# A change to a kernel

A Trainium2 kernel in raw Bass. Each change is traced through the code before it is run; then its result is given, and at the end why.

## The inputs

From the reference program:

~~~python
D_MODEL = 1024
BATCH = 1
SEQ = 512
DEPTH = 1
DEC_BATCH = 8
DEC_SEQ = 4
PAST_LEN = 256
PAGE_SIZE = 128
GDN_HEADS = 8
GDN_HEAD_DIM = 64
GDN_WIDTH = GDN_HEADS * GDN_HEAD_DIM
CONV_WIDTH = 4
CONV_DIM = 3 * GDN_WIDTH
GDN_CHUNK = 64
FOX_HEADS = 8
FOX_HEAD_DIM = 64
FOX_WIDTH = FOX_HEADS * FOX_HEAD_DIM
Q_BLOCK = 128
N_EXPERTS = 64
N_GROUPS = 8
TOPK_GROUPS = 4
TOP_K = 8
EXPERT_FF = 256
SHARED_FF = 256
ROUTED_SCALE = 2.5
DEEPNORM_ALPHA = (2.0 * DEPTH) ** 0.25
DEEPNORM_BETA = (8.0 * DEPTH) ** -0.25
LN_EPS = 1e-5
RMS_EPS = 1e-6
IN_SIZES = (CONV_DIM, GDN_WIDTH, GDN_HEADS, GDN_HEADS, FOX_WIDTH, FOX_WIDTH, FOX_WIDTH, FOX_HEADS, D_MODEL, D_MODEL)
N_IN = sum(IN_SIZES)
kernel_name = 'hybrid_gdn_fox_moe_deepnorm_adaln_step'
~~~

The reference program's inputs, by name, type and shape:

~~~text
x_prompt: float32 [1, 512, 1024]
x_sample: float32 [8, 4, 1024]
c_prompt: float32 [1, 1024]
c_sample: float32 [8, 1024]
cache_k: float32 [1, 20, 128, 8, 64]
cache_v: float32 [1, 20, 128, 8, 64]
cache_logf: float32 [1, 20, 128, 8]
state_ssm: float32 [1, 8, 8, 64, 64]
state_conv: float32 [1, 8, 3, 1536]
page_table: int32 [8, 2]
w_ada: float32 [1, 1024, 6144]
b_ada: float32 [1, 6144]
w_in: float32 [1, 1024, 5656]
conv_w: float32 [1, 4, 1536]
gdn_a_log: float32 [1, 8]
gdn_dt_bias: float32 [1, 8]
gdn_norm_g: float32 [1, 64]
fox_f_bias: float32 [1, 8]
w_branch_a: float32 [1, 512, 1024]
w_branch_b: float32 [1, 512, 1024]
w_out: float32 [1, 1024, 1024]
ln1_g: float32 [1, 1024]
ln1_b: float32 [1, 1024]
w_router: float32 [1, 1024, 64]
router_bias: float32 [1, 64]
w_gate: float32 [1, 64, 1024, 256]
w_up: float32 [1, 64, 1024, 256]
w_down: float32 [1, 64, 256, 1024]
ws_gate: float32 [1, 1024, 256]
ws_up: float32 [1, 1024, 256]
ws_down: float32 [1, 256, 1024]
ln2_g: float32 [1, 1024]
ln2_b: float32 [1, 1024]
~~~

## The kernel

This version passes the check below. Parts that the changes do not touch are left out, as marked.

~~~python
import numpy as np
import concourse.bass as bass
from concourse import mybir
F32 = mybir.dt.float32
I32 = mybir.dt.int32
U32 = mybir.dt.uint32
ALU = mybir.AluOpType
ACT = mybir.ActivationFunctionType
AX = mybir.AxisListType
P = 128
D = 1024
KD = D // P
SEQ = 512
DB, DS = 8, 4
NS_TOK = DB * DS
PT = SEQ // P
NT = PT + 1
TOK = SEQ + NS_TOK
HALF = TOK // 2
TOKS = [P] * PT + [NS_TOK]
H, HD = 8, 64
W = H * HD
CW = W // P
CONV, CT = 4, 3 * W // P
E, GRP, TOPG, TOPK = 64, 8, 4, 8
# ... lines 26 to 29 left out
SCALE = HD ** -0.5
# ... lines 31 to 38 left out
LC = 768
# ... lines 40 to 45 left out
UNITS, LOADS = [], []
def segments(size, *loads_rows):
    owner = [load for load, rows in loads_rows for _ in range(rows // size)]
    return [(slice(size * i, size * i + size), load) for i, load in enumerate(owner)]
# ... lines 50 to 74 left out
class Tick:
    live = []
    def __init__(self, nc, name):
        self.sem, self.n = nc.alloc_semaphore(name), 0
        Tick.live.append(self)
    def inc(self, ins, by=1):
        ins.then_inc(self.sem, by)
        self.n += by
        return self.n
# ... lines 84 to 87 left out
def build(nc, A, O):
    Tick.live.clear()
    sb = nc.alloc_sbuf_tensor("arena", [P, 53200], F32)
    bank = [nc.alloc_psum_tensor(f"bank{i}", [P, 512], F32) for i in range(8)]
# ... lines 92 to 107 left out
    def done(tick, ins):
        nc.vector.wait_ge(tick.sem, tick.inc(ins))
# ... lines 110 to 128 left out
    E8 = const(H, P, p=H)
    E8_all = at(c - H * P, H, P)
    E8_odd = E8_all[64:64 + H]
# ... lines 132 to 138 left out
    bias24, nega, normg = const(24), const(H), const(HD)
    sm, beta, gdec, logf = const(NT, 24), const(NT, H), const(NT, H), const(NT, H)
    nF = const(TOK, p=H)
    nF_all = at(c - TOK, TOK)
    nF_odd = nF_all[64:64 + H]
# ... lines 144 to 203 left out
    def modulate(dve, g):
        step = chained(dve, vch)
        for kk in range(4 * g, 4 * g + 4):
            run = hT[:, kk, 0:SEQ]
            step(nc.vector.tensor_scalar(run, run, modT[:, KD + kk, 0:1], modT[:, kk, 0:1], ALU.mult, ALU.add))
        seqs = hT[:, 4 * g:4 * g + 4, SEQ:TOK].rearrange("p k (b t) -> p k b t", b=DB)
        by = lambda k0: modT[:, k0 + 4 * g:k0 + 4 * g + 4, 1:DB + 1].unsqueeze(3).to_broadcast([P, 4, DB, DS])
        step(nc.vector.tensor_tensor(seqs, seqs, by(KD), ALU.mult))
        done(hT_done, nc.vector.tensor_tensor(seqs, seqs, by(0), ALU.add))
    def mod_product(pe, i, out):
        w = arrived(pe, i)
        for k in range(KD):
            q = slice(QUAD * (k % 4), QUAD * (k % 4) + QUAD)
            mm = nc.tensor.matmul(out[q, :], cT[:, k, :], w[:, k, :], start=k < 4, stop=k >= 4)
        return mm
    with nc.Block() as block:
        @block.gpsimd
        def _(pool):
# ... lines 222 to 245 left out
            step(pool.memset(nF_all, 0.0))
            step(pool.memset(E8_all, 0.0))
            for one_of in (E8, E8_odd):
# ... lines 249 to 260 left out
        def _(act):
# ... lines 262 to 267 left out
            for t in range(NT):
                n = TOKS[t]
                for half in range(2):
                    act.wait_ge(xT_mm.sem, 2 * t + half + 1)
                    src = bank[4 + (2 * t + half) % 4][:, 0:4 * n].rearrange("p (k n) -> p k n", k=4)
                    xT_sb.inc(nc.scalar.copy(hT[:, 4 * half:4 * half + 4, t * P:t * P + n], src))
# ... lines 274 to 277 left out
            small.inc(act.dma_start(normg, A["gdn_norm_g"].broadcast_to([P, HD])), 16)
# ... lines 279 to 281 left out
        def _(pe):
# ... lines 283 to 291 left out
            def modT_product(i):
                pe.wait_ge(mod_sb.sem, i + 1)
                for k in range(4):
                    cols = slice(512 * MOD_ORDER[i] + P * k, 512 * MOD_ORDER[i] + P * k + P)
# ... lines 296 to 366 left out
    QUARTERS = [(slice(QUAD * q, QUAD * q + QUAD), slice(P * q, P * q + P)) for q in range(4)]
    def sample_major(out, lhs, w):
        for k in range(KD):
            for rows, cols in QUARTERS:
                mm = nc.tensor.matmul(out[rows, 0:P], lhs[:, k, SEQ:TOK], w[:, k, cols], start=k == 0, stop=k == KD - 1)
# ... lines 372 to 377 left out
    def keep_warm(out, n):
        for _ in range(n):
            nc.tensor.matmul(out, ident, ident, start=True, stop=True)
    with nc.Block() as block:
        @block.tensor
        def _(pe):
# ... lines 384 to 404 left out
            def values(t):
                pe.wait_ge(fk_sb.sem, t // 2 + 1)
                fv_mm.inc(token_major(bank[t].ap(), t, hT, w, slice(0, W)) if t < PT else sample_major(bank[t], hT, w))
            def gates(t):
                pe.wait_ge(fk_sb.sem, CW)
                sm_mm.inc(token_major(bank[7][0:TOKS[t], 24 * t:24 * t + 24], t, hT, w24, slice(0, 24)))
# ... lines 411 to 440 left out
            keep_warm(bank[7][:, P:2 * P], 7)
# ... lines 442 to 447 left out
        def _(act):
# ... lines 449 to 453 left out
            def take_values(t):
                act.wait_ge(fv_mm.sem, t + 1)
                for rows, cols in QUARTERS if t == PT else [(slice(0, P), slice(0, W))]:
                    ins = nc.scalar.copy(v_tm[0:TOKS[t], t, cols], bank[t][rows, 0:cols.stop - cols.start])
# ... lines 458 to 470 left out
            step(nc.scalar.mul(nF[:, 0:SEQ], bank[5][0:H, :], -1.0))
            step(nc.scalar.mul(nF_odd[:, 0:SEQ], bank[5][0:H, :], -1.0))
            nF_sb.inc(nc.scalar.mul(nF[:, SEQ:TOK], bank[6][0:H, 0:NS_TOK], -1.0))
        @block.vector
        def _(dve):
# ... lines 476 to 485 left out
            step(nc.vector.tensor_tensor(sm[:, 0:PT, :], src, b24(P).to_broadcast([P, PT, 24]), ALU.add))
# ... lines 487 to 492 left out
            lf_done.inc(nc.vector.scalar_tensor_tensor(logf, sm[:, :, 16:24], 0.0, spt[:, 2, :, 16:24], ALU.min, ALU.subtract))
            step(nc.vector.scalar_tensor_tensor(gdec, sm[:, :, 8:16], 0.0, spt[:, 2, :, 8:16], ALU.max, ALU.add))
            step(nc.vector.scalar_tensor_tensor(gdec, gdec, -1.0, nega.unsqueeze(1).to_broadcast([P, NT, H]), ALU.mult, ALU.mult))
# ... lines 496 to 510 left out
    PRE = CONV - 1 + SEQ
# ... lines 512 to 514 left out
    post, post_s = [at(X0 + 10616, SEQ), at(X0 + 4096, SEQ)], at(7680, CT, NS_TOK)
# ... lines 516 to 559 left out
    def gate_z(pe, t, part, ring):
# ... lines 561 to 566 left out
        for k in range(2 * part, 2 * part + 2):
            for rows, cols in QUARTERS if t == PT else [(slice(0, P), slice(0, W))]:
# ... lines 569 to 584 left out
    def conv_in(act, m, half):
        run, seqs = windows(pre[m % 2])
        src = filled(act, ("in", m, half))
        if half == 0:
            if m >= 2:
                act.wait_ge(conv_sum.sem, m - 1)
            read(("in", m, 0), nc.scalar.copy(run[:, CONV - 1:CONV - 1 + HALF], src[:, 0:HALF]))
            return
        step = chained(act, ach)
        step(nc.scalar.copy(run[:, CONV - 1 + HALF:PRE], src[:, 0:SEQ - HALF]))
        step(nc.scalar.copy(seqs[:, :, 0:CONV - 1], histT[:, m, 0:NH].rearrange("p (b i) -> p b i", b=DB)))
        read(("in", m, 1), nc.scalar.copy(seqs[:, :, CONV - 1:], src[:, SEQ - HALF:HALF].rearrange("p (b t) -> p b t", b=DB)))
# ... lines 597 to 600 left out
    def conv_tanh(act, m):
# ... lines 602 to 604 left out
        ach.inc(nc.scalar.activation(conv_e[:, 0:SEQ], post[m % 2], ACT.Tanh))
        conv_th.inc(nc.scalar.activation(conv_e[:, SEQ:TOK], post_s[:, m, :], ACT.Tanh))
    def conv_gate(dve, m):
        step = chained(dve, vch)
        dve.wait_ge(conv_th.sem, m + 1)
        step(nc.vector.scalar_tensor_tensor(post[m % 2], conv_e[:, 0:SEQ], 1.0, post[m % 2], ALU.add, ALU.mult))
        done(conv_act, nc.vector.scalar_tensor_tensor(post_s[:, m, :], conv_e[:, SEQ:TOK], 1.0, post_s[:, m, :], ALU.add, ALU.mult))
    def conv_part(dve, m, i):
        step = chained(dve, vch)
# ... lines 614 to 616 left out
        if i == 0:
# ... lines 618 to 622 left out
            step(nc.vector.tensor_copy(cnew[:, m, 0:CONV - 1], run[:, SEQ:PRE]))
            step(nc.vector.tensor_copy(cnew[:, m, CONV - 1:].rearrange("p (b i) -> p b i", b=DB), seqs[:, :, DS:]))
            step(nc.vector.tensor_scalar(out, run[:, 0:SEQ], wi, None, ALU.mult))
            step(nc.vector.tensor_scalar(outs, seqs[:, :, 0:DS], wi, None, ALU.mult))
        else:
            step(nc.vector.scalar_tensor_tensor(out, run[:, i:i + SEQ], wi, out, ALU.mult, ALU.add))
# ... lines 629 to 641 left out
    with nc.Block() as block:
        @block.tensor
        def _(pe):
            def scores(j):
# ... lines 646 to 648 left out
                n, low, high = P * (t + 1), slice(0, HD), slice(HD, P)
# ... lines 650 to 652 left out
                nc.tensor.matmul(odd, E8_all[high, h + 1, :], nF_all[high, 0:n], start=True, stop=False)
                s_mm.inc(nc.tensor.matmul(even, E8_all[low, h, :], nF_all[low, 0:n], start=False, stop=True))
# ... lines 655 to 677 left out
            for j, (t, h) in enumerate(JOBS):
# ... lines 679 to 689 left out
                for s in range(t + 1):
                    mm = nc.tensor.matmul(bank[4][:, h * HD:(h + 1) * HD], probT[j % 2][:, s, :],
                                          v_tm[:, s, h * HD:(h + 1) * HD], start=s == 0, stop=s == t)
# ... lines 693 to 695 left out
            keep_warm(bank[0][:, 0:P], 4)
            out_transposes(PT - 1)
            keep_warm(bank[0][:, 0:P], 6)
# ... lines 699 to 720 left out
        def _(dve):
            step = chained(dve, vch)
            def normalise(t):
# ... lines 724 to 726 left out
                cols = slice(H * t, H * t + H)
                step(nc.vector.reciprocal(rinv[:, cols], rsum[:, cols]))
                src = bank[4].ap().rearrange("p (h d) -> p h d", h=H)
                o_norm.inc(nc.vector.tensor_tensor(o_rows.rearrange("p (h d) -> p h d", h=H), src,
                                                   rinv[:, cols].unsqueeze(2).to_broadcast([P, H, HD]), ALU.mult))
# ... lines 732 to 753 left out
        def _(act):
            def take_oT(t):
                src = filled(act, ("oT", t))
                read(("oT", t), nc.scalar.copy(oTb[:, :, t * P:(t + 1) * P], src.ap().rearrange("p (c n) -> p c n", c=CW)))
# ... lines 758 to 767 left out
            read("history", nc.scalar.copy(histT, src[:, 0:CT * (NH + CONV)].rearrange("p (m n) -> p m n", m=CT)))
# ... lines 769 to 771 left out
            for j, (t, h) in enumerate(JOBS):
# ... lines 773 to 778 left out
                pT_sb.inc(nc.scalar.copy(probT[j % 2][:, 0:t + 1, :].rearrange("p s n -> p (s n)"), bank[2 + j % 2][:, 0:n]))
# ... lines 780 to 789 left out
        def _(pool):
# ... lines 791 to 794 left out
            for cc in range(CW):
                for par in range(2):
                    r = slice(HD * par, HD * par + HD)
                    dst = QB[r].rearrange("p (b c t) h -> p b c t h", b=DB, c=CW)[:, :, cc, :, 2 * cc + par]
                    step(nc.gpsimd.tensor_copy(dst, fq[r, cc, SEQ:TOK].rearrange("p (b t) -> p b t", b=DB)))
# ... lines 800 to 816 left out
    with nc.Block() as block:
        @block.tensor
        def _(pe):
# ... lines 820 to 830 left out
            def score(b):
# ... lines 832 to 856 left out
                for cc in range(CW):
                    nc.tensor.matmul(new, q(cc), fk[:, cc, SEQ:TOK], start=cc == 0, stop=False)
                ss_mm.inc(nc.tensor.matmul(new, EH, nF[:, SEQ:TOK], start=False, stop=True))
# ... lines 860 to 902 left out
        def _(act):
            def take(b):
# ... lines 905 to 907 left out
                for i in range(2):
                    ins = nc.scalar.copy(kT[b % 2][:, 2 * i:2 * i + 2, :], bank[i].ap().rearrange("p (c n) -> p c n", c=2))
                    kT_sb.inc(ins) if i else ach.inc(ins)
            def take_z(t):
                n, src = TOKS[t], filled(act, ("z", t))
                for rows, cols in QUARTERS if t == PT else [(slice(0, P), slice(0, W))]:
# ... lines 914 to 931 left out
            st_sb.inc(nc.scalar.copy(oTb[:, :, SEQ:TOK], bank[4][:, 352:352 + CW * NS_TOK].rearrange("p (c n) -> p c n", c=CW)))
        @block.vector
        def _(dve):
# ... lines 935 to 947 left out
            def back(b):
# ... lines 949 to 956 left out
                so_sb.inc(nc.vector.tensor_tensor(om.rearrange("p (h d) -> p h d", h=H), bank[5][0:NS_TOK, :].rearrange(
                    "p (h d) -> p h d", h=H), MB.unsqueeze(2).to_broadcast([NS_TOK, H, HD]), ALU.mult))
# ... lines 959 to 982 left out
    GT = nF[:, 0:SEQ]
# ... lines 984 to 986 left out
    g_mm, g_sb, g_exp = Tick(nc, "decay_sums"), Tick(nc, "decay_sums_copied"), Tick(nc, "decays_done")
    ab_done = Tick(nc, "sample_gates_done")
    scr = nc.dram_tensor("sample_rows", (DB, H, DS, 3, HD), F32).ap()
    scr_ab = nc.dram_tensor("sample_gates", (DB, H, DS, 2), F32).ap()
    scr_o = nc.dram_tensor("sample_out", (DB, H, DS, HD), F32).ap()
# ... lines 992 to 1014 left out
    def later_piece(pe, p):
# ... lines 1016 to 1034 left out
        if kind == "raw":
            for k in range(KD):
                q = slice(QUAD * (k % 4), QUAD * (k % 4) + QUAD)
# ... lines 1038 to 1047 left out
    def later_pieces(pe, place, count):
        for p in PIECES[next_piece[0]:next_piece[0] + count]:
            later_piece(pe, p)
        next_piece[0] += count
        ends[place] = sum(q[0] != "gate" or q[4] == 1 for q in PIECES[0:next_piece[0]])
    def later_out(act, place):
        while fill_rd.n < ends[place]:
# ... lines 1055 to 1058 left out
            if p[0] == "raw":
                if p[1]:
                    act.wait_ge(fill_mm.sem, GROUP_OF[("rows", p[1] - 1)] + 1)
                fill_rd.inc(nc.scalar.copy(raw, src.ap()))
            elif p[0] == "rows":
# ... lines 1064 to 1066 left out
                fill_rd.inc(nc.scalar.copy(mrow, src[:, 0:P]))
# ... lines 1068 to 1070 left out
            else:
# ... lines 1072 to 1075 left out
                fill_rd.inc(nc.scalar.copy(stage[j % 2][:, half * HALF:(half + 1) * HALF], src[:, 0:HALF]))
# ... lines 1077 to 1079 left out
    with nc.Block() as block:
        @block.tensor
        def _(pe):
# ... lines 1083 to 1091 left out
            g_mm.inc(mm)
# ... lines 1093 to 1096 left out
            later_pieces(pe, "squares", 6)
            later_pieces(pe, "norms", 6)
        @block.vector
        def _(dve):
            step = chained(dve, vch)
            for t in range(NT):
                x = qkv_tm[:, t, 0:2 * W]
                step(nc.vector.tensor_tensor(tmp1, x, x, ALU.mult))
                step(nc.vector.tensor_reduce(ss[:, t, :], tmp1.rearrange("p (h d) -> p h d", d=HD), AX.X, ALU.add))
            done(sq_sum, nc.vector.tensor_scalar(ss, ss, RMS_EPS, None, ALU.add))
            dve.wait_ge(g_mm.sem, 1)
            step(nc.vector.tensor_copy(G, bank[0][:, 0:32].rearrange("p (t h) -> p t h", t=PT)))
            step(nc.vector.tensor_scalar(negG, G, -1.0, None, ALU.mult))
            step(nc.vector.tensor_copy(gs[:, 3], bank[2][:, 0:32].rearrange("p (t h) -> p t h", t=PT)))
            step(nc.vector.tensor_copy(GT, bank[1][0:H, :]))
            done(g_sb, nc.vector.tensor_tensor(kdf, bank[0][:, 32:64].rearrange("p (t h) -> p t h", t=PT), G, ALU.subtract))
            dve.wait_ge(sq_root.sem, 1)
            step(nc.vector.reciprocal(ss, ss))
            step(nc.vector.tensor_scalar(ss[:, :, 0:H], ss[:, :, 0:H], HD ** -0.5, None, ALU.mult))
            for t in reversed(range(NT)):
                x = qkv_tm[:, t, 0:2 * W].rearrange("p (h d) -> p h d", d=HD)
                step(nc.vector.tensor_tensor(x, x, ss[:, t, :].unsqueeze(2).to_broadcast([P, 2 * H, HD]), ALU.mult))
        @block.scalar
        def _(act):
            step = chained(act, ach)
            step(nc.scalar.copy(ab[:, :, 0], beta[0:NS_TOK, PT, :]))
            ab_done.inc(nc.scalar.activation(ab[:, :, 1], gdec[0:NS_TOK, PT, :], ACT.Exp))
            act.wait_ge(cn_mm.sem, 1)
# ... lines 1125 to 1130 stand in the diff
            g_exp.inc(nc.scalar.activation(gs[:, 2:4], gs[:, 2:4], ACT.Exp))
            act.wait_ge(sq_sum.sem, 1)
            sq_root.inc(nc.scalar.activation(ss, ss, ACT.Sqrt))
            later_out(act, "norms")
        @block.sync
        def _(sp):
            load_later(sp, 1)
            sp.wait_ge(fill_mm.sem, slab_end[1])
            load_later(sp, 2)
            sp.wait_ge(ab_done.sem, 1)
            for b in range(DB):
                rows_out.inc(sp.dma_start(scr_ab[b].rearrange("h t c -> t h c"), ab[DS * b:DS * b + DS]), 16)
            sp.wait_ge(cn_sb.sem, 3)
            n = CONV - 1
            stored.inc(sp.dma_start(A["conv_prompt"][0, 0], cnew_rows[0:n, :]), 16)
            stored.inc(sp.dma_start(A["conv_sample"][0].rearrange("b i c -> (b i) c"), cnew_rows[n:n + NH, :]), 16)
            sp.wait_ge(stored.sem, stored.n)
    trT = at(X0 + 9472, 4, CW, P)
    gqT_of = [trT[:, 3], gqT_odd]
    rows_of = [at(T1 + 6912, 4, W), at(T1 + 9472, 4, W)]
    kd_of = [at(T2, W), at(T1 + 8960, W)]
    dec_of = [at(T2 + 512, H, P), at(T2 + 1536, H, P)]
    Lm_of = [at(T2 + 2560, H, P), at(X0 + 4096, H, P)]
    Tm, Um, LT = (at(T2 + 3584 + 1024 * i, H, P) for i in range(3))
    P1 = LT
    NB = P // 16
    i16, x16, p16 = (at(a, 8, 16) for a in (i16_at, x16_at, p16_at))
    n16_d = nc.dram_tensor("key_blocks", (NB, H, 16, 16), F32).ap()
    x16_d = nc.dram_tensor("key_block_inverses", (NB, H, 2, 8, 16), F32).ap()
    S = at(T2 + 6656, CW, HD)
    u = at(T2 + 6912, W)
    sS, stmp = at(T1, HD, 32), at(T1 + 2048, HD, 32)
    sx = at(X0 + 13696, DS, 3, HD)
    sab, snab = at(X0 + 13696 + 768, DS, 2), at(X0 + 13696 + 776, DS)
    sv, so, skv = at(X0 + 13696 + 784, DS, 32), at(X0 + 13696 + 912, DS, 32), at(X0 + 13696 + 1040, 32)
    in_load, s_zero = Tick(nc, "sample_state_loaded"), Tick(nc, "state_zeroed")
    r_done, tr_mm, tr_sb, kk_mm, dec_sub, dec_exp, lt_done = (Tick(nc, n) for n in (
        "scaled_rows", "gdn_T_in_psum", "gdn_T_copied", "kk_product", "decay_diffs", "decay_matrix", "LT_done"))
    lm_done, p1_mm, p1_sb, q_mm, u_sb, t_mm, t_sb = (Tick(nc, n) for n in (
        "level_blocks_copied", "LT_product", "LT_product_copied", "TLT_product", "inverse_updated", "inverse_T", "inverse_T_copied"))
    w_mm, w1_sb, w2_sb, un_mm, un_sb, od_mm, st_sb2, o_sb = (Tick(nc, n) for n in (
        "w_products", "w1_copied", "w2_copied", "state_read", "u_done", "o_product", "state_updated", "o_copied"))
    state_out, so_back = Tick(nc, "sample_state_stored"), Tick(nc, "sample_out_moved")
    i16_made, lm_zero, by_in = Tick(nc, "block_identity_made"), Tick(nc, "level_blocks_zeroed"), Tick(nc, "scales_in_psum")
    n16_out, n16_in, x16_done, x16_out, um_in = (Tick(nc, n) for n in (
# ... lines 1176 to 1181 stand in the diff
        @block.tensor
        def _(pe):
            col = lambda h: slice((h % 4) * P, (h % 4 + 1) * P)
            part_of = lambda h: slice(HD * (h % 2), HD * (h % 2) + HD)
            half_of = lambda h: slice(HD * (h // 2), HD * (h // 2) + HD)
            def keys_and_decays(t):
                rows4 = rows_of[t % 2]
                pe.wait_ge(r_done.sem, 3 * t + 2)
                srcs = [qkv_tm[:, t, W:2 * W], rows4[:, 0], qkv_tm[:, t, 0:W], rows4[:, 1]]
                for i, s in enumerate(srcs):
                    if t and i == 2:
                        pe.wait_ge(u_sb.sem, 4 * t)
                    for cc in range(CW):
                        mm = nc.tensor.transpose(bank[i][:, cc * P:(cc + 1) * P], s[:, cc * P:(cc + 1) * P], ident)
# ... lines 1196 to 1203 stand in the diff
                    r = part_of(h)
# ... lines 1205 to 1211 stand in the diff
                if t:
                    pe.wait_ge(o_sb.sem, t)
                for hb in range(2):
                    for h in range(4 * hb, 4 * hb + 4):
                        mm = nc.tensor.transpose(bank[hb][:, col(h)], Um[:, h, :], ident)
                    t_mm.inc(mm)
                for l in range(NL):
                    k = 2 * (NL * t + l)
                    pe.wait_ge(lm_done.sem, t + 1)
                    for hb in range(2):
                        pe.wait_ge(t_sb.sem, k + hb + 1)
                        for h in range(4 * hb, 4 * hb + 4):
                            mm = nc.tensor.matmul(bank[hb][:, col(h)], Lm_of[l][:, h, :], Tm[:, h, :], start=True, stop=True)
                        p1_mm.inc(mm)
                    for hb in range(2):
                        pe.wait_ge(p1_sb.sem, k + hb + 1)
                        for h in range(4 * hb, 4 * hb + 4):
                            mm = nc.tensor.matmul(bank[2 + hb][:, col(h)], P1[:, h, :], Um[:, h, :], start=True, stop=True)
                        q_mm.inc(mm)
                    if l == 0:
                        later_pieces(pe, (t, "level"), 1)
                        for hb in range(2):
                            pe.wait_ge(u_sb.sem, k + hb + 1)
                            for h in range(4 * hb, 4 * hb + 4):
                                mm = nc.tensor.transpose(bank[hb][:, col(h)], Um[:, h, :], ident)
                            t_mm.inc(mm)
            def weighted_rows(t):
# ... lines 1239 to 1241 left out
                    pe.wait_ge(lt_done.sem, t + 2)
                for h in range(H):
                    nc.tensor.matmul(bank[4][:, HD * h:HD * h + HD], Um[:, h, :], rows4[:, 3, HD * h:HD * h + HD], start=True, stop=True)
                for h in range(H):
                    mm = nc.tensor.matmul(bank[5][part_of(h), (h // 2) * P:(h // 2 + 1) * P], rows4[:, 2, HD * h:HD * h + HD], Um[:, h, :],
                                          start=True, stop=True)
                w_mm.inc(mm)
                later_pieces(pe, (t, "w"), 1)
                pe.wait_ge(w1_sb.sem, t + 1)
                pe.wait_ge(w2_sb.sem, t + 1)
            def states(t, ch):
                nw2T, kd, dec, gqT = rows_of[t % 2][:, 1].rearrange("p (c n) -> p c n", c=CW), kd_of[t % 2], dec_of[t % 2], gqT_of[t % 2]
                n = 2 * t + ch
                pe.wait_ge(st_sb2.sem, n) if n else pe.wait_ge(s_zero.sem, 1)
                k = slice(64 * ch, 64 * ch + 64)
                for h in range(H):
                    r = part_of(h)
                    mm = nc.tensor.matmul(bank[3 * (h % 2)][k, half_of(h)], nw2T[r, h // 2, k], S[r, h // 2, :], start=True, stop=True)
                un_mm.inc(mm)
                later_pieces(pe, (t, "state", ch), 1)
                pe.wait_ge(un_sb.sem, 2 * n + 2)
                for h in range(H):
                    c64, r = slice(HD * h, HD * h + HD), part_of(h)
                    nc.tensor.matmul(bank[1 + 3 * (h % 2)][k, half_of(h)], gqT[r, h // 2, k], S[r, h // 2, :], start=True, stop=True)
                    nc.tensor.matmul(bank[5][k, c64], dec[k, h, k], u[k, c64], start=True, stop=True)
                    mm = nc.tensor.matmul(bank[2][r, (h // 2) * HD:(h // 2 + 1) * HD], kd[k, c64], u[k, c64], start=True, stop=True)
                od_mm.inc(mm)
            later_pieces(pe, "state before", 2)
            keys_and_decays(0)
            for t in range(PT):
                levels(t)
                if t + 1 < PT:
# ... lines 1274 to 1280 stand in the diff
        @block.vector
        def _(dve):
            step = chained(dve, vch)
            hd = lambda v: v.rearrange("p (h d) -> p h d", h=H)
            wide = lambda v: v.unsqueeze(2).to_broadcast([P, H, HD])
            def scaled_rows(t, i):
                q, k, v = (hd(qkv_tm[:, t, W * j:W * j + W]) for j in range(3))
                r4 = rows_of[t % 2]
                if i == 0 and t:
                    dve.wait_ge(by_in.sem, t)
                    if t >= 2:
                        dve.wait_ge(od_mm.sem, 2 * (t - 1))
                out, x, by, in_psum = ((r4[:, 0], k, beta, 2), (r4[:, 1], q, gam, 0), (r4[:, 3], v, beta, 2), (kd_of[t % 2], k, kdf, 1),
                                       (r4[:, 2], hd(r4[:, 0]), gam, 0))[i]
                ins = nc.vector.tensor_tensor(hd(out), x, wide(by[:, t, :] if t == 0 else by_psum[:, in_psum]), ALU.mult)
                step(ins) if i in (2, 3) else done(r_done, ins)
            def keys_and_decays(t):
                dec = dec_of[t % 2]
                dve.wait_ge(kk_mm.sem, t + 1)
                for i in range(2):
                    d4 = bank[i].ap().rearrange("p (h n) -> p h n", h=4)
                    done(dec_sub, nc.vector.tensor_tensor(d4, d4, decneg.unsqueeze(1).to_broadcast([P, 4, P]), ALU.add))
                dve.wait_ge(dec_exp.sem, t + 1)
                for i in range(4):
                    pair = bank[KK_BANK[i]].ap().rearrange("p (h w n) -> p h w n", h=2, w=2)
                    first = 4 * (i % 2) + i // 2
                    hs = slice(first, first + 3, 2)
                    step(nc.vector.tensor_tensor(LT[:, hs, :], pair[:, :, 0, :], dec[:, hs, :], ALU.mult))
# ... lines 1309 to 1321 stand in the diff
                    hs = slice(4 * hb, 4 * hb + 4)
                    dve.wait_ge(q_mm.sem, k + hb + 1)
                    done(u_sb, nc.vector.tensor_tensor(Um[:, hs, :], Um[:, hs, :], bank[2 + hb].ap().rearrange("p (h n) -> p h n", h=4), ALU.subtract))
            def states(t, ch):
                w1 = rows_of[t % 2][:, 0]
                n = 2 * t + ch
                k = slice(64 * ch, 64 * ch + 64)
                dve.wait_ge(un_mm.sem, n + 1)
                for par in range(2):
                    done(un_sb, nc.vector.tensor_tensor(hd(u[k])[:, par::2, :], hd(bank[3 * par][k, :])[:, 0:CW, :], hd(w1[k])[:, par::2, :], ALU.add))
                step(nc.vector.tensor_tensor(S_kept, S, glast[:, ch, t, :].unsqueeze(2).to_broadcast([P, CW, HD]), ALU.mult))
                dve.wait_ge(od_mm.sem, n + 1)
                done(st_sb2, nc.vector.tensor_tensor(S, S_kept, bank[2][:, 0:256].rearrange("p (c d) -> p c d", c=CW), ALU.add))
            for i in range(2):
                scaled_rows(0, i)
            done(s_zero, nc.vector.memset(S, 0.0))
            step(nc.vector.memset(Um, 0.0))
            for Lm in Lm_of:
                done(lm_zero, nc.vector.memset(Lm, 0.0))
            for i in range(2, 5):
                scaled_rows(0, i)
            keys_and_decays(0)
            dve.wait_ge(i16_made.sem, 2)
            step(nc.vector.tensor_copy(x16[:, :, 0:1], i16[:, :, 0:1]))
            block_inverses(0)
            for t in range(PT):
                q = hd(qkv_tm[:, t, 0:W])
                if t + 1 < PT:
                    scaled_rows(t + 1, 0)
                    scaled_rows(t + 1, 1)
                inverse_level(t, 0)
                if t + 1 < PT:
                    for i in range(2, 5):
                        scaled_rows(t + 1, i)
                inverse_level(t, 1)
                if t + 1 < PT:
# ... lines 1358 to 1366 stand in the diff
                    step(nc.vector.tensor_copy(q[:, par::2, :], hd(bank[1 + 3 * par][:, :])[:, 0:CW, :]))
                done(o_sb, nc.vector.tensor_tensor(qkv_tm[:, t, 0:W], qkv_tm[:, t, 0:W], bank[5].ap(), ALU.add))
                if t < PT - 1:
                    step(nc.vector.tensor_tensor(u, qkv_tm[:, t, 0:W], qkv_tm[:, t, 0:W], ALU.mult))
                    step(nc.vector.tensor_reduce(ro[:, t, :], hd(u), AX.X, ALU.add))
        @block.scalar
        def _(act):
            def keys_and_decays(t):
                dec = dec_of[t % 2]
                act.wait_ge(tr_mm.sem, t + 1)
                if t >= 2:
                    act.wait_ge(od_mm.sem, 2 * (t - 1))
                for i in range(4):
                    dst = gqT_of[t % 2] if i == 3 else trT[:, i]
                    tr_sb.inc(nc.scalar.copy(dst, bank[i].ap().rearrange("p (c n) -> p c n", c=CW)))
                later_out(act, (t, "transposes"))
                for h in range(H):
                    act.wait_ge(dec_sub.sem, 2 * t + h // 4 + 1)
                    ins = nc.scalar.activation(dec[:, h, :], bank[h // 4][:, (h % 4) * P:(h % 4 + 1) * P], ACT.Exp, bias=negG[:, t, h:h + 1])
                    dec_exp.inc(ins) if h == H - 1 else ach.inc(ins)
                if t:
# ... lines 1388 to 1394 stand in the diff
                for b in range(2):
                    rows, cols = slice(64 * b, 64 * b + 32), slice(64 * b + 32, 64 * b + 64)
                    ins = nc.scalar.copy(Lm_of[1][rows, :, cols], LT[rows, :, cols])
                    lm_done.inc(ins) if b else ach.inc(ins)
                if t == 0:
                    scales_to_psum(1)
                    later_out(act, (t, "decay"))
            def scales_to_psum(t):
                ach.inc(nc.scalar.copy(by_psum[:, 0:2], gs[:, 1:3, t, :]))
                by_in.inc(nc.scalar.copy(by_psum[:, 2], beta[:, t, :]))
            def take_T(t, l):
                k = 2 * (NL * t + l)
                for hb in range(2):
                    act.wait_ge(t_mm.sem, k + hb + 1)
                    t_sb.inc(nc.scalar.copy(Tm[:, 4 * hb:4 * hb + 4, :], bank[hb].ap().rearrange("p (h n) -> p h n", h=4)))
            def take_P1(t, l):
                k = 2 * (NL * t + l)
                for hb in range(2):
                    act.wait_ge(p1_mm.sem, k + hb + 1)
                    p1_sb.inc(nc.scalar.copy(P1[:, 4 * hb:4 * hb + 4, :], bank[hb].ap().rearrange("p (h n) -> p h n", h=4)))
            later_out(act, "state before")
            keys_and_decays(0)
            for t in range(PT):
# ... lines 1418 to 1431 left out
                for place in ((t, "w"), (t, "state", 0), (t, "state between"), (t, "state", 1)):
# ... lines 1433 to 1436 left out
        def _(sp):
# ... lines 1438 to 1443 left out
            for half in range(2):
                r = slice(64 * half, 64 * half + 64)
                in_load.inc(sp.dma_start(sS[r], st[:, :, 32 * half:32 * half + 32]), 16)
                in_load.inc(sp.dma_start(sx[r], scr.rearrange("b h t i d -> (b h) t i d")), 16)
                in_load.inc(sp.dma_start(sab[r], scr_ab.rearrange("b h t c -> (b h) t c")), 16)
            def send_later(j):
                before = max(i for i in range(j) if LATER[i][1] == LATER[j][1])
                sp.wait_ge(fill_mm.sem, slab_end[before])
                load_later(sp, j)
            def store_key_blocks(t):
                sp.wait_ge(lt_done.sem, t + 1)
                for a in range(NB):
                    b16 = slice(16 * a, 16 * a + 16)
                    n16_out.inc(sp.dma_start(n16_d[a].rearrange("h j i -> j h i"), LT[b16, :, b16]), 16)
            def load_key_blocks(t):
                sp.wait_ge(n16_out.sem, 16 * NB * (t + 1))
                for g in range(2):
                    n16_in.inc(sp.dma_start(n16[64 * g:64 * g + 64], n16_d.rearrange("a h j i -> (a h) j i")), 16)
            def move_block_inverses(t):
                sp.wait_ge(x16_done.sem, t + 1)
                for g in range(2):
                    x16_out.inc(sp.dma_start(x16_d[:, :, g].rearrange("a h r i -> (a h) r i"), x16[64 * g:64 * g + 64]), 16)
                sp.wait_ge(x16_out.sem, 32 * (t + 1))
                for a in range(NB):
                    b16 = slice(16 * a, 16 * a + 16)
# ... lines 1469 to 1476 stand in the diff
            store_key_blocks(1)
            load_key_blocks(1)
            send_later(7)
            move_block_inverses(1)
            send_later(8)
            store_key_blocks(2)
            load_key_blocks(2)
            send_later(9)
            move_block_inverses(2)
            send_later(10)
            store_key_blocks(3)
            load_key_blocks(3)
            send_later(11)
            move_block_inverses(3)
            sp.wait_ge(st_sb2.sem, 2 * PT)
            sv4 = A["ssm_prompt"][0, 0].rearrange("(c two) k v -> two k c v", two=2)
            for par in range(2):
                stored.inc(sp.dma_start(sv4[par], S[64 * par:64 * par + 64]), 16)
        @block.gpsimd
        def _(pool):
            step = chained(pool, gch)
            for g in range(2):
                half = i16[64 * g:64 * g + 64]
                step(pool.memset(half, 0.0))
                i16_made.inc(pool.affine_select(out=half, in_=half, compare_op=ALU.not_equal, fill=1.0, base=8 * g,
                                                pattern=[[1, 8], [-1, 16]], channel_multiplier=0))
            pool.wait_ge(i16_made.sem, 2)
            for t in range(NT):
                z = z_tm[:, t, :].rearrange("p (h d) -> p h d", h=H)
                step(nc.gpsimd.tensor_tensor(z, z, normg.unsqueeze(1).to_broadcast([P, H, HD]), ALU.mult))
            pool.wait_ge(in_load.sem, 96)
            for half in range(2):
                r = slice(64 * half, 64 * half + 64)
                step(nc.gpsimd.tensor_copy(sv[r], sx[r, :, 2, 32 * half:32 * half + 32]))
            step(nc.gpsimd.tensor_scalar(snab, sab[:, :, 1], -1.0, None, ALU.mult))
            over_v = lambda x: x.unsqueeze(2).to_broadcast([P, HD, 32])
            by_v = stmp.rearrange("p k v -> p v k")
            TT, TS = nc.gpsimd.tensor_tensor, nc.gpsimd.tensor_scalar
            def sum_keys(out):
                n = HD // 2
# ... lines 1517 to 1520 left out
            for t in range(DS):
# ... lines 1522 to 1527 left out
                step(TT(stmp, over_v(kt), skv.unsqueeze(1).to_broadcast([P, HD, 32]), ALU.mult))
# ... lines 1529 to 1534 left out
            for half in range(2):
                r = slice(64 * half, 64 * half + 64)
# ... lines 1537 to 1552 left out
    with nc.Block() as block:
        @block.vector
        def _(dve):
# ... lines 1556 to 1562 left out
            done(ro_sum, nc.vector.tensor_scalar(ro, ro, 1.0 / HD, RMS_EPS, ALU.mult, ALU.add))
            dve.wait_ge(ro_root.sem, 1)
            step(nc.vector.reciprocal(ro, ro))
            for t in range(NT):
# ... lines 1567 to 1569 left out
                step(nc.vector.tensor_tensor(hd(o), hd(qkv_tm[:, t, 0:W]), ro[:, t, :].unsqueeze(2).to_broadcast([P, H, HD]), ALU.mult))
                done(on_done, nc.vector.tensor_tensor(o, o, z_tm[:, t, :], ALU.mult))
        @block.tensor
        def _(pe):
# ... lines 1574 to 1585 left out
            keep_warm(bank[3][:, 0:P], 6)
        @block.scalar
        def _(act):
            act.wait_ge(ro_sum.sem, 1)
            ro_root.inc(nc.scalar.activation(ro, ro, ACT.Sqrt))
            for t in range(NT):
                n = TOKS[t]
                act.wait_ge(onT_mm.sem, t + 1)
                onT_sb.inc(nc.scalar.copy(oTa[:, :, t * P:t * P + n], bank[t % 2][:, 0:CW * n].rearrange("p (c n) -> p c n", c=CW)))
# ... lines 1595 to 1638 left out
    over_d = nc.dram_tensor("overflow_table", (OVER, 2), I32).ap()
# ... lines 1640 to 1642 left out
    def load_mod(eng, dst, i, tick):
        cols = slice(D * i, D * i + D)
# ... lines 1645 to 1653 left out
    with nc.Block() as block:
# ... lines 1655 to 1666 left out
        def _(pool):
# ... lines 1668 to 1675 left out
            step(pool.iota(tokval[:, PT, :], pattern=[[1, TOPK]], base=SEQ * TOPK, channel_multiplier=TOPK, **fl))
# ... lines 1677 to 1762 left out
        both = gate_up_slot(n)
# ... lines 1764 to 1773 left out
    def row_indices(step, slots_f, floor_f, to_rows, from_rows):
        step(nc.vector.tensor_scalar(floor_f, slots_f, 1.0 / TOPK, -0.4375, ALU.mult, ALU.add))
        step(nc.vector.tensor_scalar(floor_f, floor_f, 8388608.0, None, ALU.add))
        step(nc.vector.tensor_scalar(floor_f, floor_f, 8388608.0, None, ALU.subtract))
# ... lines 1778 to 1852 left out
    one = [(slice(0, P), 0)]
# ... lines 1854 to 1862 left out
    with nc.Block() as block:
        @block.sync
        def _(sp):
# ... lines 1866 to 1886 left out
            def late(i):
                e = sp.value_load(over_d[bass.ds(i, 1), 0:1], min_val=0, max_val=E - 1)
                row = sp.value_load(over_d[bass.ds(i, 1), 1:2], min_val=0, max_val=E * LC - P)
                sp.wait_ge(ov_turn.sem, i + 1)
                load_expert(sp, 0, e, ov_w, ov_w)
                sp.dma_start(ov_f, list_rows[bass.ds(row, P), :]).then_inc(ov_l.sem, 16)
            late_units(sp, "sp", late)
            sp.wait_ge(all_rows.sem, 1)
            for t in TAIL:
                n = TOKS[t]
                if t == PT:
                    src = y_d[SEQ * TOPK:TOK * TOPK, :].rearrange("(i q c) d -> q i (c d)", q=4, c=2)
# ... lines 1899 to 1910 left out
        def _(pe):
            def out_rows(t, *halves):
                for half in halves:
                    pe.wait_ge(wo_read.sem, 2 * (t - 1) + half + 1)
                    wo_mm.inc(token_major(bank[half].ap(), t, mT, wo[half], slice(0, 512)) if t < PT else sample_major(bank[half], mT, wo[half]))
# ... lines 1916 to 1925 left out
            def logits(t):
# ... lines 1927 to 1932 left out
                if t < PT:
                    mm = token_major(out[:, 0:E], t, hT, wr, slice(0, E))
                else:
                    for k in range(KD):
                        for q in range(4):
                            mm = nc.tensor.matmul(out[QUAD * q:QUAD * q + QUAD, 0:E], hT[:, k, SEQ:TOK], wr[:, k, :],
# ... lines 1939 to 1946 left out
            def up(t):
# ... lines 1948 to 1955 left out
                for k in range(KD):
                    for q in range(4) if t == PT else ():
                        mm = nc.tensor.matmul(out[QUAD * q:QUAD * q + QUAD, 0:P], hT[:, k, SEQ:TOK], ws[0][:, q // 2, k, P * (q % 2):P * (q % 2) + P],
# ... lines 1959 to 2141 left out
        def _(act):
# ... lines 2143 to 2153 left out
            def take_h2T(t):
                n = TOKS[t]
                for half in range(2):
                    act.wait_ge(h2T_mm.sem, 2 * t + half + 1)
                    src = bank[2 + half][:, 0:4 * n].rearrange("p (k n) -> p k n", k=4)
                    h2T_sb.inc(nc.scalar.copy(hT[:, 4 * half:4 * half + 4, t * P:t * P + n], src))
# ... lines 2160 to 2170 left out
            def shared_hiddenT(t):
# ... lines 2172 to 2176 left out
                sT_sb.inc(nc.scalar.copy(shT[:, :, 0:n], src[:, 0:2 * n].rearrange("p (k n) -> p k n", k=2)))
# ... lines 2178 to 2200 left out
            def xT_low(u):
# ... lines 2202 to 2204 left out
                nc.scalar.copy(XT[u % 2][:, 0:4, :], bank[0].ap().rearrange("p (k n) -> p k n", k=4)).then_inc(xt_a.sem, 1)
# ... lines 2206 to 2210 left out
            def y_low(u):
# ... lines 2212 to 2214 left out
                nc.scalar.copy(Yb[u % RY][:, 0:512], bank[5][:, :]).then_inc(y_a.sem, 1)
# ... lines 2216 to 2231 left out
            def late(i):
                act.wait_ge(ov_xt.sem, i + 1)
                nc.scalar.copy(XT[0][:, 0:4, :], bank[0].ap().rearrange("p (k n) -> p k n", k=4)).then_inc(ov_xa.sem, 1)
# ... lines 2235 to 2237 left out
                nc.scalar.copy(Yb[0][:, 0:512], bank[5][:, :]).then_inc(ov_ya.sem, 1)
            late_units(act, "act", late)
            def diagonals(i):
                if i >= 2:
                    act.wait_ge(sum_mm.sem, i - 1)
                if TAIL[i] == PT:
                    for c in range(2):
                        for q in range(4):
                            rows = slice(QUAD * q, QUAD * q + QUAD)
# ... lines 2247 to 2263 left out
        def _(pool):
# ... lines 2265 to 2276 left out
            def gather(u):
                if u >= RX:
                    pool.wait_ge(xt_mm.sem, 2 * (u - RX) + 2)
                col = UNITS[u][0]
                gather_rows(Xg[u % RX], from_rows[:, col:col + 1]).then_inc(g_ld[u % RX].sem, 16)
            def scatter(u):
                pool.wait_ge(y_a.sem, u + 1)
                pool.wait_ge(y_v.sem, u + 1)
                col = UNITS[u][0]
                scatter_rows(to_rows[:, col:col + 1], Yb[u % RY]).then_inc(y_out[u % RY].sem, 16)
# ... lines 2287 to 2313 left out
        def _(dve):
# ... lines 2315 to 2320 left out
            def layernorm(t):
# ... lines 2322 to 2326 left out
                for half in range(2):
                    dve.wait_ge(wo_mm.sem, 2 * t + half + 1)
                    for rows, part in QUARTERS if t == PT else [(slice(0, P), slice(0, 512))]:
                        cols = slice(512 * half + part.start, 512 * half + part.stop)
# ... lines 2331 to 2339 left out
                step(TS(r, r, stat[0:n, 12:13], stat[0:n, 13:14], ALU.subtract, ALU.mult))
# ... lines 2341 to 2351 left out
            def choose(t):
# ... lines 2353 to 2361 left out
                other, own = gsc[:, t, :].unsqueeze(1).to_broadcast([P, 8, 8]), gsc[:, t, :].unsqueeze(2).to_broadcast([P, 8, 8])
# ... lines 2363 to 2368 left out
                step(TS(rank8[:, t, :], rank8[:, t, :], 1e30, 1e30, ALU.mult, ALU.subtract))
                g8 = lambda v: v[:, t, :].rearrange("p (g e) -> p g e", g=8)
                step(TT(g8(msk), g8(sbias), rank8[:, t, :].unsqueeze(2).to_broadcast([P, 8, 8]), ALU.add))
# ... lines 2372 to 2374 left out
            def address(t):
# ... lines 2376 to 2383 left out
                else:
                    for q in range(4):
                        rows = slice(QUAD * q, QUAD * q + QUAD)
# ... lines 2387 to 2398 left out
            def shared_fold(t):
                n = TOKS[t]
                dve.wait_ge(sd_mm.sem, t + 1)
                for half in range(2):
                    cols = slice(512 * half, 512 * half + 512)
# ... lines 2404 to 2407 left out
            def totals():
                done(tot_done, TT(base, base, ebase, ALU.subtract))
            def rank_experts():
                ids, e = iotaE[0:E], iotap[0:E]
                step(STT(keyf, base[0:E], float(E), ids, ALU.mult, ALU.subtract))
                dve.wait_ge(cnt_mm.sem, 1)
                count = bank[7][0:E, E:E + 1]
                step(STT(keyp, count, float(E), e, ALU.mult, ALU.subtract))
# ... lines 2416 to 2420 left out
            def order_and_excess():
# ... lines 2422 to 2424 left out
                step(TT(excess, by_rank[:, 1:2], caps, ALU.subtract))
# ... lines 2426 to 2429 left out
            def overflow_rows():
# ... lines 2431 to 2434 left out
                step(TT(sums[:, 0:1], sums[:, 0:1], over, ALU.subtract))
                step(TS(m1s, ids, sums[:, 0:1], None, ALU.is_ge))
                step(TT(m1s, m1s, m2s, ALU.subtract))
# ... lines 2438 to 2460 left out
            def unit_indices():
                dve.wait_ge(lists_in.sem, 16)
                step(nc.vector.tensor_copy(quad, ranked[:, 0:QUAD].unsqueeze(1).to_broadcast([E, 4, QUAD])))
                done(dup_done, nc.vector.tensor_copy(twice, ranked[:, 0:64].unsqueeze(1).to_broadcast([E, 2, 64])))
                dve.wait_ge(unit_mm.sem, 1)
                got = bank[5]
                low, high, last = slice(0, 64), slice(64, P), slice(96, P)
# ... lines 2468 to 2508 left out
            def fold_beside(kind, t):
# ... lines 2510 to 2513 left out
                cols = slice(512 * half, 512 * half + 512)
# ... lines 2515 to 2556 left out
            def late(i):
# ... lines 2558 to 2562 left out
                nc.vector.tensor_scalar(ov_floor, ov_floor, 8388608.0, None, ALU.subtract).then_inc(ov_c3.sem, 1)
# ... lines 2564 to 2577 left out
            for i, t in enumerate(TAIL):
# ... lines 2579 to 2584 left out
                for half in range(2):
                    cols = slice(512 * half, 512 * half + 512)
# ... lines 2587 to 2602 left out
                step(STT(a, a, st[:, 12:13], lng2[0:n], ALU.subtract, ALU.mult))
# ... lines 2604 to 2608 left out
OUT = dict(y_prompt=(1, SEQ, D), y_sample=(DB, DS, D), k_prompt=(1, 1, SEQ, H, HD), v_prompt=(1, 1, SEQ, H, HD),
           logf_prompt=(1, 1, SEQ, H), ssm_prompt=(1, 1, H, HD, HD), conv_prompt=(1, 1, CONV - 1, 3 * W),
           k_sample=(1, DB, DS, H, HD), v_sample=(1, DB, DS, H, HD), logf_sample=(1, DB, DS, H),
           ssm_sample=(1, DB, H, HD, HD), conv_sample=(1, DB, CONV - 1, 3 * W))
# ... lines 2613 to 2626 left out
~~~

## The check

Each version is built for the chip and then run in the instruction-level simulator with its race detector on. The run must end, and the outputs must be finite and agree with the reference within bounds. A version can fail by a data race, a semaphore race, a deadlock, NaN or inf, wrong values, a read of memory that it has not written, or a refusal by the build. The simulator fills memory that was never written with NaN and refuses most reads of bytes that still belong to an earlier tile.

## Change 1, to the kernel above

~~~diff
--- before.py
+++ after.py
@@ -1125,6 +1125,8 @@
             n = CONV - 1 + NH
             for i in range(3):
                 cn_sb.inc(nc.scalar.copy(cnew_rows[:, 512 * i:512 * i + 512], bank[3 + i][0:n, :]))
+            act.wait_ge(g_mm.sem, 1)
+            step(nc.scalar.copy(nF_odd[:, 0:SEQ], bank[1][0:H, :]))
             later_out(act, "squares")
             act.wait_ge(g_sb.sem, 1)
             step(nc.scalar.activation(gam, G, ACT.Exp))
@@ -1176,6 +1178,8 @@
         "key_blocks_stored", "key_blocks_loaded", "block_inverses_done", "block_inverses_stored", "block_inverses_loaded"))
     S_kept, ro = at(T1 + 4096, CW, HD), at(T1 + 12216, NT, H)
     by_psum = bank[5][:, P:P + 3 * H].rearrange("p (i h) -> p i h", h=H)
+    xp = bank[2][:, 256:384].rearrange("p (r i) -> p r i", r=8)
+    xp_made = Tick(nc, "block_identity_in_psum")
     NL = 2
     KK_BANK = (2, 3, 4, 5)
     with nc.Block() as block:
@@ -1196,8 +1200,9 @@
                 tr_mm.inc(mm)
                 later_pieces(pe, (t, "transposes"), 1)
                 pe.wait_ge(tr_sb.sem, 4 * t + 2)
-                for h in range(H):
-                    nc.tensor.matmul(bank[h // 4][:, col(h)], E8[:, h, :], GT[:, t * P:(t + 1) * P], start=True, stop=True)
+                for i in range(H):
+                    h, half = (i // 2, slice(0, HD)) if i % 2 == 0 else (4 + i // 2, slice(HD, P))
+                    nc.tensor.matmul(bank[h // 4][:, col(h)], E8_all[half, h, :], nF_all[half, t * P:(t + 1) * P], start=True, stop=True)
                 pe.wait_ge(tr_sb.sem, 4 * t + 4)
                 pe.wait_ge(r_done.sem, 3 * t + 3)
                 for h in range(H):
@@ -1205,7 +1210,7 @@
                     mm = nc.tensor.matmul(bank[KK_BANK[2 * (h % 2) + h // 4]][:, 256 * (h // 2 % 2):256 * (h // 2 % 2) + 256], trT[r, 0, h // 2, :],
                                           trT[r, 1:3, h // 2, :], start=True, stop=True)
                 kk_mm.inc(mm)
-                later_pieces(pe, (t, "decay"), 15 if t == 0 else 4)
+                later_pieces(pe, (t, "decay"), 14 if t == 0 else 4)
             def levels(t):
                 later_pieces(pe, (t, "inverse back"), 2)
                 pe.wait_ge(um_in.sem, 16 * NB * (t + 1))
@@ -1274,7 +1279,7 @@
                     keys_and_decays(t + 1)
                 weighted_rows(t)
                 states(t, 0)
-                later_pieces(pe, (t, "state between"), 3 if t + 1 < PT else 2)
+                later_pieces(pe, (t, "state between"), (4, 4, 3, 1)[t])
                 states(t, 1)
             assert next_piece[0] == len(PIECES)
             keep_warm(bank[0][:, 384:512], 9)
@@ -1309,13 +1314,14 @@
                     ins = nc.vector.tensor_tensor(dec[:, hs, :], pair[:, :, 1, :], dec[:, hs, :], ALU.mult)
                     done(lt_done, ins) if i == 3 else step(ins)
             def block_inverses(t):
+                dve.wait_ge(xp_made.sem, t + 1)
                 dve.wait_ge(n16_in.sem, 32 * (t + 1))
                 for j in range(15):
                     n = 15 - j
-                    row = (i16 if j == 0 else x16)[:, :, j:j + 1].to_broadcast([P, 8, n])
+                    row = xp[:, :, j:j + 1].to_broadcast([P, 8, n])
                     step(nc.vector.tensor_tensor(p16[:, :, 0:n], row, n16[:, j:j + 1, j + 1:16].to_broadcast([P, 8, n]), ALU.mult))
-                    ins = nc.vector.tensor_tensor(x16[:, :, j + 1:16], (i16 if j == 0 else x16)[:, :, j + 1:16], p16[:, :, 0:n], ALU.subtract)
-                    done(x16_done, ins) if j == 14 else step(ins)
+                    step(nc.vector.tensor_tensor(xp[:, :, j + 1:16], xp[:, :, j + 1:16], p16[:, :, 0:n], ALU.subtract))
+                done(x16_done, nc.vector.tensor_copy(x16[:, :, 1:16], xp[:, :, 1:16]))
             def inverse_level(t, l):
                 k = 2 * (NL * t + l)
                 for hb in range(2):
@@ -1358,9 +1364,10 @@
                     keys_and_decays(t + 1)
                 dve.wait_ge(w_mm.sem, t + 1)
                 done(w1_sb, nc.vector.tensor_copy(rows_of[t % 2][:, 0], bank[4].ap()))
+                if t + 1 < PT:
+                    step(nc.vector.memset(Um, 0.0))
                 states(t, 0)
                 if t + 1 < PT:
-                    step(nc.vector.memset(Um, 0.0))
                     block_inverses(t + 1)
                 states(t, 1)
                 for par in range(2):
@@ -1388,7 +1395,9 @@
                     later_out(act, (t, "decay"))
                 act.wait_ge(lt_done.sem, t + 1)
                 if t == 0:
+                    act.wait_ge(i16_made.sem, 2)
                     act.wait_ge(lm_zero.sem, 2)
+                xp_made.inc(nc.scalar.copy(xp, i16))
                 for b in range(4):
                     rows, cols = slice(32 * b, 32 * b + 16), slice(32 * b + 16, 32 * b + 32)
                     ach.inc(nc.scalar.copy(Lm_of[0][rows, :, cols], LT[rows, :, cols]))
@@ -1469,8 +1478,8 @@
                     um_in.inc(sp.dma_start(Um[b16, :, b16], x16_d[a].rearrange("h g r i -> (g r) h i")), 16)
             send_later(3)
             store_key_blocks(0)
+            load_key_blocks(0)
             send_later(4)
-            load_key_blocks(0)
             send_later(5)
             move_block_inverses(0)
             send_later(6)
~~~

### Trace

1. The hunks, in order.
- H1: ScalarE gains `act.wait_ge(g_mm.sem, 1)` and a copy `bank[1][0:H, :]` to `nF_odd[:, 0:SEQ]`.
- H2: new view `xp = bank[2][:, 256:384]`, new Tick `xp_made`.
- H3: the decay matmuls use `E8_all[half]` and `nF_all[half]` with 64 contraction rows, alternating between banks 0 and 1.
- H4: "decay" pieces at t=0 go from 15 to 14.
- H5: "state between" pieces become (4, 4, 3, 1).
- H6: `block_inverses` works in `xp`, waits on `xp_made`, and ends with a copy to `x16`.
- H7: `memset(Um)` moves before `states(t, 0)`.
- H8: ScalarE waits on `i16_made` and writes `xp` from `i16` after `lt_done`.
- H9: `load_key_blocks(0)` moves ahead of `send_later(4)`.

2. H1, the readers of bank 1. TensorE ends the decay sums with `g_mm.inc(mm)`. VectorE already has:
`dve.wait_ge(g_mm.sem, 1)`
`step(nc.vector.tensor_copy(G, bank[0]...))`, the `negG` op, the copy from `bank[2]`, then
`step(nc.vector.tensor_copy(GT, bank[1][0:H, :]))`
`done(g_sb, ...)`.
The new ScalarE read covers the same 512 columns of bank 1 on partitions 0 to 7, which lie in quadrant 0.

3. Does anything order the two reads? ScalarE's sequence is: three `cn_sb` copies, `wait_ge(g_mm.sem, 1)`, the new copy, `later_out(act, "squares")`, and only then `act.wait_ge(g_sb.sem, 1)`. So the wait on VectorE's completion comes after the new read. On VectorE, the waits before the `GT` copy are its own chain, its own `sq_sum`, and `g_mm`. Its first wait on ScalarE is `sq_root`, after `g_sb`. Both engines are released by the same increment and neither waits for the other. Before the change ScalarE's printed reads in this block were of banks 3 to 5 and the fill banks of `later_out`, whose numbers are left out.

4. What that overlap means. The Trainium skill, page "PSUM — Partial Sum Buffer", states that two different engines on one bank and quadrant at once raise `PSUM_COLLISION`, a ScalarE read against a VectorE read included, and that colliding readers mostly get wrong data. The new line is therefore an unordered cross-engine access to bank 1, quadrant 0. The missing order holds on every schedule. Overlap in real time depends on timing, since VectorE first runs ten square-and-reduce ops. Whether the simulator's detector reports a pair of two reads, the Trainium skill does not say.

5. H1, the destination. `nF_odd = nF_all[64:64 + H]` and `GT = nF[:, 0:SEQ]` occupy different partitions, so the two SBUF writes are disjoint. The form is legal: `nc.scalar.mul(nF_odd[:, 0:SEQ], bank[5][0:H, :], -1.0)` has 8 partitions on each side, fp32, starting at partitions 0 and 64, and the new copy has identical shapes. The printed earlier reader of `nF_all[high]` is the prompt attention, two blocks before.

6. H3, indices. i=0..7 gives h = 0, 4, 1, 5, 2, 6, 3, 7. Even i takes rows 0:64 and bank 0; odd i takes rows 64:128 and bank 1. All eight heads are covered once, with `col(h)` disjoint inside each bank. Rows 8 to 63 and 72 to 127 were zeroed by `pool.memset(nF_all, 0.0)` and `pool.memset(E8_all, 0.0)`, so they add nothing. Rows 64 to 71 now hold the same sums as `GT`. The two row tiles write different banks, so row tiles never meet in one bank among these eight.

7. H3, neighbours. The earlier TensorE writes to banks 0 and 1 are the transposes, finished by `tr_mm` and copied out by `pe.wait_ge(tr_sb.sem, 4 * t + 2)`. The following key products go to banks 2 to 5. The fill banks of `later_piece` are left out. `nF_odd` is written in the previous block, as `GT` is.

8. H2, H6 and H8, the life of `xp` at t=0. Bank 2 holds a key product, read by VectorE until `done(lt_done, ins)`. ScalarE writes `xp` after `act.wait_ge(lt_done.sem, t + 1)`, and `i16` is complete by `i16_made >= 2`. The write is fp32, a four-byte type, and so is its source `i16` if `at` gives arena views. VectorE waits `xp_made >= 1`. Each op has one PSUM tensor input in the product, and one in the subtraction with `p16` in SBUF. The next TensorE write to bank 2 is in `levels(0)`, after `um_in`, which follows `x16_done` through `move_block_inverses`. The final copy raises `x16_done`, so that order is kept. Column 0 of `x16` comes from the existing copy of `i16[:, :, 0:1]`.

9. The life of `xp` at t+1 (1 to 3). ScalarE writes `xp` after `lt_done >= t + 2`. TensorE's next write to bank 2 is in `states(t, 0)`, columns 0:256, after `un_sb >= 4t + 2`. Is the `xp` write ordered before it? `weighted_rows(t)` ends with `pe.wait_ge(w2_sb.sem, t + 1)`. If the `w2_sb` copy follows `keys_and_decays(t + 1)` on ScalarE, that closes it; those lines (1418 to 1431) are left out.

10. VectorE's use of `xp`. The order is `states(t, 0)`, `block_inverses(t + 1)`, `states(t, 1)`. `states(t, 0)` waits `od_mm >= 2t + 1`, so TensorE's first write has finished. TensorE's second write waits `un_sb >= 4t + 4`, which VectorE raises in `states(t, 1)` after the chained inverse ends. `start=True` on columns 0:256 clears bits, not data, so columns 256:384 survive. The next ScalarE write of `xp` follows `lt_done >= t + 3`, later on VectorE. At t=3 no inverse runs. `xp_made` counts 1 to 4 and matches `t + 1`.

11. H7. `memset(Um)` now follows `dve.wait_ge(w_mm.sem, t + 1)`, and `w_mm` is attached to the last matmul reading `Um`. The Trainium skill, page "TensorE: Matmul & The Clock Gate", says matmuls end in program order, so all readers are done. The DMA into `Um` follows `x16_done`, later in the chain.

12. H4 and H5, counts. Old: 15 + (3+3+3+2) = 26. New: 14 + (4+4+3+1) = 26. The assertion on `len(PIECES)` holds, and `later_out` follows `ends[place]`.

13. H4, H5 and H9, cycles. After t=0's decay TensorE is one piece behind the old order, level after t=0's "state between", one ahead after t=1 and t=2, level at the end. Being one ahead could need a slab sent after `move_block_inverses`; that move depends on `lt_done`, `xp_made` and `states(t, 0)`, all before "state between". Being one behind delays `send_later(5)` if its `slab_end` falls on the fifteenth piece, but the two "inverse back" pieces run before the `um_in` wait. `PIECES` and `slab_end` are left out, so no cycle can be shown. H9 only moves a load that depends on SyncE's own stores.

14. Weighing. The first fault in program order, and the only one the printed lines establish, is the ScalarE read of `bank[1][0:H, :]` unordered against VectorE's `GT` copy from the same bank and quadrant. The `xp` write against `states(t, 0)` is second and rests on unseen lines; a deadlock from moved pieces is third and unshown. The forecast is a PSUM bank conflict reported as a data race, with a pass remaining possible if read-against-read pairs go unreported.

Verdict before the run: it fails with a data race (chance of passing: 36 in 100).

### Result

The version failed with a data race.

~~~text
PsumBankConflict: PSUM bank conflict (core 0): DVE READ(bank1) and the earlier Activation READ(bank1) both use PSUM bank 1, partitions 0-31, and nothing orders them: the earlier instruction is Activation instruction #226 and engine DVE is only synchronized with Activation instructions through #220.
Prior Instruction I-3898 : ACT TensorCopy wait:S[decay_sums]>=1 out=[dt.float32@arena_set+3449084:[[53200, 8], [1, 512]]] in=[dt.float32@bank1_set:[[512, 8], [1, 512]]]  update:S[scalar_step]++1
Current Instruction I-3869 : DVE TensorCopy wait:S[vector_step]>=207 out=[dt.float32@arena_set+44284:[[53200, 8], [1, 512]]] in=[dt.float32@bank1_set:[[512, 8], [1, 512]]]  update:S[vector_step]++1
~~~

## Trying a fix

Steps 2 to 4 found it: Activation #226, I-3898, and DVE I-3869 both read bank 1, partitions 0-31, released by `decay_sums` alone; DVE is synchronized only through #220. Placing the copy after `g_sb` supplies the order.

~~~diff
--- before.py
+++ after.py
@@ -1126,8 +1126,7 @@
             for i in range(3):
                 cn_sb.inc(nc.scalar.copy(cnew_rows[:, 512 * i:512 * i + 512], bank[3 + i][0:n, :]))
-            act.wait_ge(g_mm.sem, 1)
-            step(nc.scalar.copy(nF_odd[:, 0:SEQ], bank[1][0:H, :]))
             later_out(act, "squares")
             act.wait_ge(g_sb.sem, 1)
+            step(nc.scalar.copy(nF_odd[:, 0:SEQ], bank[1][0:H, :]))
             step(nc.scalar.activation(gam, G, ACT.Exp))
             g_exp.inc(nc.scalar.activation(gs[:, 2:4], gs[:, 2:4], ACT.Exp))
~~~

`g_sb` is raised after the chained `GT` copy, and that copy follows `g_mm`, so the ScalarE read comes after both VectorE's read and TensorE's sums. The next block still finds `nF_odd` complete. No wait is added, and no other engine waits on the moved copy's increment, so no new cycle arises. What remains is the `xp` write in bank 2 against `states(t, 0)`, which likely rests on the left-out `w2_sb` copy coming later on ScalarE, and the moved pieces. A pass is more likely than not. Chance of passing: 77 in 100.

The patched version passed the check.

The run confirms that the moved copy is ordered after VectorE's read and that no other fault showed; the patched version was not run on a chip. Each of the two copies reads only partitions 0 to 7; "partitions 0-31" in the message is the quadrant that they share. The move cures the fault and keeps the copy and every other hunk; the copy's own wait on `g_mm` can go because `g_sb` is raised after it. It gives up the chance for the copy to run beside VectorE's reads of the other banks or before `later_out(act, "squares")`. No second printed place shows the same slip.

## Why change 1 failed

The rule is in the Trainium skill, page "PSUM — Partial Sum Buffer": two engines must not access one bank and quadrant at once, even when both read. Before the change, no printed ScalarE line of this block read bank 1, so the `GT` copy needed only `g_mm`. A chip is exposed too: by that page, overlapping reads mostly return wrong data; whether these two overlap in time there was not tested.

The trace in hindsight. The forecast of the trace was right, and steps 3 and 4, which decided it, hold. The result settles the doubt of steps 4 and 14: the detector reports a pair of reads.

Steps 7, 9 and 13 rested on left-out lines, as did "if `at` gives arena views" in step 8. The patched version keeps the `xp` write, the bank 2 matmul of `states(t, 0)` and the new piece counts, and it passed. The second and third suspects of step 14 are therefore no fault in the simulator, though the lines that order the `xp` write remain unseen.

To carry over. When a change adds an access to a PSUM bank, waiting for the producing matmul may not be enough: list the accesses of every other engine to that bank and quadrant, reads included, and find the waits that put one wholly before the other.
